# A change to a kernel

A Trainium2 kernel in Tile for eight cores. Each change is traced through the code before it is run; then its result is given, and at the end why.

## The inputs

From the reference program:

~~~python
D_MODEL = 1024
BATCH = 1
SEQ = 512
DEPTH = 2
GRID_W = 64
CTX_LEN = 256
N_MIXERS = 2
N_SSD_LAYERS = (DEPTH + 1) // 2
N_POOL_LAYERS = DEPTH // 2
EPS = 1e-6
SSD_D_INNER = 2 * D_MODEL
SSD_HEAD_DIM = 64
SSD_HEADS = SSD_D_INNER // SSD_HEAD_DIM
SSD_GROUPS = 8
SSD_HPG = SSD_HEADS // SSD_GROUPS
SSD_STATE = 128
SSD_CONV = 5
SSD_CHUNK = 128
SSD_BC_DIM = SSD_GROUPS * SSD_STATE
SSD_CONV_DIM = SSD_D_INNER + 2 * SSD_BC_DIM
SSD_IN_DIM = SSD_D_INNER + SSD_CONV_DIM + 2 * SSD_HEADS
POOL_WINDOWS = (2, 4, 8, 16)
POOL_GROUPS = len(POOL_WINDOWS)
POOL_GROUP_DIM = D_MODEL // POOL_GROUPS
PEER_HEADS = 8
PEER_NKEYS = 128
PEER_EXPERTS = PEER_NKEYS * PEER_NKEYS
PEER_DKEY = 256
PEER_HALF = PEER_DKEY // 2
PEER_TOPK = 16
PEER_BLOCK = 128
kernel_name = 'hybrid_ssd_pool_peer_dit'
~~~

The reference program's inputs, by name, type and shape, before any split over the cores:

~~~text
x: bfloat16 [1, 512, 1024]
c: bfloat16 [1, 1024]
ctx: bfloat16 [1, 256, 1024]
c_ctx: bfloat16 [1024]
mod_w: bfloat16 [2, 1024, 6144]
mod_b: bfloat16 [2, 6144]
norm_w: bfloat16 [2, 2, 1024]
ssd_in_w: bfloat16 [1, 1024, 6208]
ssd_conv_w: bfloat16 [1, 5, 4096]
ssd_conv_b: bfloat16 [1, 4096]
ssd_dt_bias: bfloat16 [1, 2, 32]
ssd_a_log: bfloat16 [1, 2, 32]
ssd_d: bfloat16 [1, 32]
ssd_norm_w: bfloat16 [1, 2048]
ssd_out_w: bfloat16 [1, 2048, 1024]
pool_w: bfloat16 [1, 4, 256, 256]
pool_scale: bfloat16 [1, 1024]
peer_q_w: bfloat16 [2, 1024, 2048]
peer_keys: bfloat16 [2, 8, 2, 128, 128]
peer_u: bfloat16 [2, 16384, 1024]
peer_v: bfloat16 [2, 16384, 1024]
final_norm_w: bfloat16 [1024]
~~~

## The kernel

This version passes the check below. Parts that the changes do not touch are left out, as marked.

~~~python
import numpy as np
import ml_dtypes
import concourse.bass as bass
from concourse import mybir
# ... lines 5 to 10 stand in the diff
RG = [list(range(8))]
EPS = 1e-6
ds = bass.ds
NPB = ml_dtypes.bfloat16
# ... lines 15 to 17 left out
def _consts():
    ident = np.eye(128, dtype=np.float32)
    iota = np.tile(np.arange(128, dtype=np.float32)[None], (128, 1))
    s = np.arange(128)[:, None]
# ... lines 22 to 40 stand in the diff
    for g, k in enumerate((2, 4, 8, 16)):
        lo = k // 2
        hi = k - 1 - lo
        def win(n):
            m = np.zeros((n, n), np.float32)
            for t in range(n):
                a, b = max(t - lo, 0), min(t + hi + 1, n)
                m[t, a:b] = 1.0 / (b - a)
            return m
        rw, cw = win(8), win(64)
# ... lines 51 to 57 stand in the diff
    if dbg is None:
# ... lines 59 to 66 stand in the diff
    x, ctx = ins["x"], ins["ctx"]
    cp = tc.sbuf_pool(name="const", bufs=1)
    wp = tc.sbuf_pool(name="wts", bufs=1)
    pp = tc.psum_pool(name="ps", bufs=1)
    with cp as cpool, wp as wpool, pp as psum:
        def mm_ps(shape=(128, 512), dt=F32, tag="mm", bufs=4):
            return psum.tile(list(shape), dt, name=tag, tag=tag, bufs=bufs)
        def tp_ps(shape, dt=BF):
# ... lines 75 to 131 stand in the diff
                    T.matmul(me_ps[:, c, :], lhsT=mw0[:, c, k, :], rhs=scb[:, :, k], start=(k == 0), stop=(k == 7))
            me = cpool.tile([128, 4], F32, name="me")
            V.tensor_tensor(out=me[:].rearrange("p (c v) -> p c v", v=2), in0=me_ps[:],
                            in1=vc[:, 48:50].unsqueeze(2).to_broadcast([128, 2, 2]), op=OP.add)
            with tc.collective(replica_groups=RG, shared_outs=[mallc[:]], sems=1) as cc:
# ... lines 137 to 150 stand in the diff
                (rv,) = cc.sems
                inc = cc.remote_dma_broadcast_einops(mall[:], ml_sb[:], remote_sem=rv, repeat="R p f -> S p R f")
                cc.wait_inc(rv, inc, acquire=[mall[:]])
        def mcol(l, c):
# ... lines 155 to 161 stand in the diff
        V.tensor_copy(xT[:], xo_ps[:])
        UT = wpool.tile([128, 8, 2048], BF, name="UT")
        KT = wpool.tile([128, 16, 128], BF, name="KT")
        W = {}
        def load_v(l):
            VW = wpool.tile([128, 16, 1024], BF, name="VW", tag="QV")
            W["V"] = VW
            vv = ins["peer_v"][l].rearrange("(e p) d -> p e d", p=128)
            for j in range(4):
                SY.dma_start(out=VW[:, j * 4:(j + 1) * 4, :], in_=vv[:, j * 4:(j + 1) * 4, :])
        def load_peer(l):
            kn = wpool.tile([128, 16, 128], BF, name="kn")
            SY.dma_start(out=kn[:], in_=ins["peer_keys"][l].rearrange("h k n c -> n (h k) c"))
            QW = wpool.tile([128, 8, 2048], BF, name="QW", tag="QV")
            W["Q"] = QW
            SY.dma_start(out=QW[:], in_=ins["peer_q_w"][l].rearrange("(k p) n -> p k n", p=128))
            for j in range(2):
                kp = tp_ps([128, 8, 128])
                for i in range(8):
                    T.transpose(kp[:, i, :], kn[:, j * 8 + i, :], identb)
                S.copy(KT[:, j * 8:(j + 1) * 8, :], kp[:])
            uv = ins["peer_u"][l].rearrange("(e p) d -> p e d", p=128)
            for e in range(16):
                un = wpool.tile([128, 1024], BF, name="un", bufs=3)
                SY.dma_start(out=un[:], in_=uv[:, e, :])
                up = tp_ps([128, 8, 128])
                for k in range(8):
                    T.transpose(up[:, k, :], un[:, k * 128:(k + 1) * 128], identb)
                if e % 2 == 0:
# ... lines 191 to 207 stand in the diff
                V.tensor_tensor(out=hx[:], in0=hx[:], in1=vc[:, 32:40].unsqueeze(2).to_broadcast([128, 8, 64]), op=OP.mult)
                hb = pool.tile([128, 8, 64], BF, name="hb")
                V.tensor_copy(hb[:], hx[:])
                return hb, hx
            gs = pool.tile([128, 8], F32, name="gs")
            V.scalar_tensor_tensor(out=gs[:], in0=mcol(l, scale_c), scalar=1.0, in1=nw(l, n), op0=OP.add, op1=OP.mult)
            V.tensor_tensor(out=hx[:], in0=hx[:], in1=gs[:].unsqueeze(2).to_broadcast([128, 8, 64]), op=OP.mult)
            hb = pool.tile([128, 8, 64], BF, name="hb")
            shb = mcol(l, shift_c).unsqueeze(2).to_broadcast([128, 8, 64])
            if want_f32:
                V.tensor_tensor(out=hx[:], in0=hx[:], in1=shb, op=OP.add)
                V.tensor_copy(hb[:], hx[:])
            else:
                V.tensor_tensor(out=hb[:], in0=hx[:], in1=shb, op=OP.add)
            return hb, hx
        with tc.sbuf_pool(name="ssd", bufs=1) as sp:
            hvf = sp.tile([8, 4], F32, name="hvf")
            cc_ = sp.tile([8, 768], F32, name="cc_")
            ub = sp.tile([8, 512], BF, name="ub")
# ... lines 227 to 229 left out
            cctx = sp.tile([128, 3, 256], BF, name="cctx")
            sz = sp.tile([128, 2, 512], BF, name="sz")
            with tc.sbuf_pool(name="ssdb", bufs=1) as sb:
# ... lines 233 to 262 stand in the diff
                    V.scalar_tensor_tensor(out=gsc[:], in0=mallc[:, :, 3], scalar=1.0, in1=nw(0, 0), op0=OP.add, op1=OP.mult)
# ... lines 264 to 272 stand in the diff
                for (o, n) in ((0, 512), (512, 256)):
                    dp = mm_ps()
                    for k in range(8):
                        T.matmul(dp[0:8, 0:n], lhsT=iwdt[:, k].rearrange("p d h -> p (d h)"), rhs=hT[:, k, o:o + n],
                                 start=(k == 0), stop=(k == 7))
                    V.tensor_scalar(dtr[:, o:o + n], dp[0:8, 0:n], hvf[:, 0:1], None, OP.add)
                e1 = sb.tile([8, 768], F32, name="e1")
                S.activation(e1[:], dtr[:], AF.Abs)
                S.activation(e1[:], e1[:], AF.Exp, scale=-1.0)
                S.activation(e1[:], e1[:], AF.Ln, bias=1.0)
                dt = sb.tile([8, 768], F32, name="dt")
                V.scalar_tensor_tensor(out=dt[:], in0=dtr[:], scalar=0.0, in1=e1[:], op0=OP.max, op1=OP.add)
                ac = sb.tile([8, 1], F32, name="ac")
# ... lines 286 to 303 stand in the diff
                S.activation(w6[:], w6[:], AF.Exp)
                V.tensor_tensor(out=w6[:], in0=w6[:], in1=dt[:].rearrange("p (c l) -> p c l", l=128), op=OP.mult)
                u4 = sb.tile([8, 4, 128], F32, name="u4")
                V.tensor_tensor(out=u4[:], in0=tu[:, 0:4].unsqueeze(2).to_broadcast([8, 4, 128]), in1=c6[:, 0:4], op=OP.add)
                S.activation(ub[:], u4[:].rearrange("p c l -> p (c l)"), AF.Exp)
                et = sb.tile([8, 6], F32, name="et")
                S.activation(et[:], tot[:], AF.Exp)
# ... lines 311 to 317 stand in the diff
                T.matmul(eb_ps[:], lhsT=one8[:], rhs=etd[:].rearrange("p a b -> p (a b)"), start=True, stop=True)
                V.tensor_copy(etb[:].rearrange("p a b -> p (a b)"), eb_ps[:])
                dw_ps = sm_ps([128, 2, 6, 8])
                for c in range(6):
                    T.transpose(dw_ps[:, 0, c, :], dt[:, c * 128:(c + 1) * 128], identf[0:8, 0:8])
                    T.transpose(dw_ps[:, 1, c, :], w6[:, c, :], identf[0:8, 0:8])
                V.tensor_copy(dwt[:], dw_ps[:])
                dbg("dwt", dwt[:])
                diag = sb.tile([128, 20, 128], BF, name="diag")
                for i in range(20):
                    V.tensor_scalar(diag[:, i, :], identb, vc[:, 64 + i:65 + i], None, OP.mult)
                px = sb.tile([128, 4, 516], BF, name="px")
                pc = sb.tile([128, 3, 260], BF, name="pc")
                V.memset(px[:, :, 0:2], 0.0)
                V.memset(px[:, :, 514:516], 0.0)
                V.memset(pc[:, :, 0:2], 0.0)
                V.memset(pc[:, :, 258:260], 0.0)
                for m in range(4):
                    col = 256 + m * 128
                    p1 = mm_ps()
                    for k in range(8):
                        T.matmul(p1[:], lhsT=iw[:, k, col:col + 128], rhs=hT[:, k, 0:512], start=(k == 0), stop=(k == 7))
                    V.tensor_copy(px[:, m, 2:514], p1[:])
                    if m < 3:
                        p2 = mm_ps()
                        for k in range(8):
                            T.matmul(p2[:, 0:256], lhsT=iw[:, k, col:col + 128], rhs=hT[:, k, 512:768], start=(k == 0), stop=(k == 7))
# ... lines 345 to 356 stand in the diff
                    for k in range(8):
                        T.matmul(p1[:], lhsT=iw[:, k, m * 128:(m + 1) * 128], rhs=hT[:, k, 0:512], start=(k == 0), stop=(k == 7))
                    S.activation(sz[:, m, :], p1[:], AF.Silu)
# ... lines 360 to 365 stand in the diff
                for c in range(6):
                    src = cx[:, :, c * 128:(c + 1) * 128] if c < 4 else cctx[:, :, (c - 4) * 128:(c - 3) * 128]
                    tpx = tp_ps([128, 3, 128])
                    for m in range(3):
                        T.transpose(tpx[:, m, :], src[:, m, :], identb)
                    S.copy(bt[:, c, :], tpx[:, 2, :])
                    xin = tpx[:, 0:2, :].rearrange("p a b -> p (a b)").rearrange("p (h q) -> p h q", h=4)
                    for d in range(2):
                        if c < 4:
                            V.tensor_tensor(out=xd[:, c, d, :].rearrange("p (h q) -> p h q", h=4), in0=xin,
                                            in1=dwt[:, 0, c, d * 4:d * 4 + 4].unsqueeze(2).to_broadcast([128, 4, 64]), op=OP.mult)
                        V.tensor_tensor(out=xw[:, c, d, :].rearrange("p (h q) -> p h q", h=4), in0=xin,
                                        in1=dwt[:, 1, c, d * 4:d * 4 + 4].unsqueeze(2).to_broadcast([128, 4, 64]), op=OP.mult)
                sin = sd.tile([128, 2, 4, 256], BF, name="sin")
                for d in range(2):
                    order = [4, 5, 0, 1, 2, 3] if d == 0 else [5, 4, 3, 2, 1, 0]
                    st = sd.tile([128, 256], F32, name="st", bufs=2)
                    for i, c in enumerate(order):
# ... lines 384 to 387 left out
                        s_ps = mm_ps()
# ... lines 389 to 391 left out
                        else:
                            V.tensor_tensor(out=st[:].rearrange("p (h q) -> p h q", h=4), in0=st[:].rearrange("p (h q) -> p h q", h=4),
                                            in1=etb[:, d * 4:d * 4 + 4, c].unsqueeze(2).to_broadcast([128, 4, 64]), op=OP.mult)
                            V.tensor_tensor(out=st[:], in0=st[:], in1=s_ps[:, 0:256], op=OP.add)
                gt_ps = mm_ps()
                for c in range(4):
                    T.matmul(gt_ps[:, c * 128:(c + 1) * 128], lhsT=cx[:, 2, c * 128:(c + 1) * 128],
# ... lines 399 to 429 stand in the diff
                vsq = sd.tile([128, 2, 512], BF, name="vsq")
                ow = sd.tile([128, 2, 1024], BF, name="ow")
                SY.dma_start(out=ow[:], in_=ins["ssd_out_w"][0].rearrange("(a p) n -> p a n", p=128)[:, ds(pid * 2, 2), :])
                for j in range(2):
                    V.tensor_scalar(ow[:, j, :], ow[:, j, :], vc[:, 84 + j:85 + j], None, OP.mult)
                for j in range(2):
                    y_ps = mm_ps()
# ... lines 437 to 446 left out
                    yv = sd.tile([128, 512], F32, name="yv", bufs=2)
                    V.scalar_tensor_tensor(out=yv[:], in0=cx[:, j, :], scalar=dcol[:, j:j + 1], in1=y_ps[:], op0=OP.mult, op1=OP.add)
                    V.tensor_tensor(out=vb[:, j, :], in0=yv[:], in1=sz[:, j, :], op=OP.mult)
                    S.activation(vsq[:, j, :], vb[:, j, :], AF.Square)
                dbg("vb", vb[:])
                ys = sd.tile([128, 8, 9, 64], BF, name="ys")
                yr = sd.tile([128, 8, 9, 64], BF, name="yr")
                for n in range(9):
                    o_ps = mm_ps()
                    for j in range(2):
                        T.matmul(o_ps[:], lhsT=onesb if n == 8 else ow[:, j, n * 128:(n + 1) * 128],
# ... lines 458 to 468 left out
                    cc.wait_inc(rv, inc, acquire=[yr[:]])
                red = mm_ps()
                red2 = sm_ps([128, 64])
# ... lines 472 to 481 stand in the diff
                V.tensor_tensor(out=yo[:], in0=yo[:], in1=mcol(0, 2).unsqueeze(2).to_broadcast([128, 8, 64]), op=OP.mult)
# ... lines 483 to 488 stand in the diff
                dbg("hh%d" % l, hb[:])
                ha = sp.tile([128, 8, 8, 64], BF, name="ha")
                with tc.collective(replica_groups=RG, shared_outs=[ha[:]], sems=1) as cc:
                    (rv,) = cc.sems
                    inc = cc.remote_dma_broadcast_einops(ha[:].rearrange("p r k t -> p r (k t)"), hb[:].rearrange("p k t -> p (k t)"),
                                                         remote_sem=rv, repeat="R p f -> S p R f")
                    cc.wait_inc(rv, inc, acquire=[ha[:]])
                qT = sp.tile([128, 16, 64], BF, name="qT")
                for j in range(2):
                    qp = mm_ps()
# ... lines 499 to 506 left out
                for half in range(2):
                    sps = mm_ps()
                    for hq in range(4):
                        for hh in range(2):
                            s_ = (hh * 4 + hq) * 2 + half
                            T.matmul(sps[hh * 64:hh * 64 + 64, hq * 128:(hq + 1) * 128], lhsT=qT[:, s_, :], rhs=KT[:, s_, :],
# ... lines 513 to 518 stand in the diff
                    tmp = sp.tile([128, 128], F32, name="tmp", bufs=2)
                    V.max(out=tv[:, s_, 0:8], in_=sc_[:, s_, :])
                    V.max_index(out=ti[:, s_, 0:8], in_max=tv[:, s_, 0:8], in_values=sc_[:, s_, :])
# ... lines 522 to 527 left out
                V.tensor_tensor(out=cand[:], in0=tv[:, 0:4, :].unsqueeze(3).to_broadcast([128, 4, 16, 16]),
                                in1=tv[:, 4:8, :].unsqueeze(2).to_broadcast([128, 4, 16, 16]), op=OP.add)
                top = sp.tile([128, 4, 16], F32, name="top")
                pos = sp.tile([128, 4, 16], U32, name="pos")
                for q in range(4):
                    cq = cand[:, q].rearrange("p a b -> p (a b)")
                    tmp2 = sp.tile([128, 256], F32, name="tmp2", bufs=2)
# ... lines 535 to 541 left out
                V.tensor_tensor(out=ex[:], in0=top[:], in1=top[:, :, 0:1].to_broadcast([128, 4, 16]), op=OP.subtract)
                S.activation(ex[:], ex[:], AF.Exp)
                zz = sp.tile([128, 4], F32, name="zz")
                V.tensor_reduce(out=zz[:], in_=ex[:], axis=AX.X, op=OP.add)
                V.reciprocal(out=zz[:], in_=zz[:])
                V.tensor_tensor(out=pk[:, 2], in0=ex[:], in1=zz[:].unsqueeze(2).to_broadcast([128, 4, 16]), op=OP.mult)
# ... lines 548 to 553 left out
                for w in range(2):
                    E_ = V if w == 0 else G
                    eq = sp.tile([128, 64, 16], F32, name="eq%d" % w)
                    V.tensor_tensor(out=eq[:], in0=paf[:, w, :].unsqueeze(2).to_broadcast([128, 64, 16]),
                                     in1=iotab[:, 0:16].unsqueeze(1).to_broadcast([128, 64, 16]), op=OP.is_equal)
                    eq4 = eq[:].rearrange("p (q k) a -> p q k a", q=4)
                    E_.tensor_tensor(out=eq4, in0=eq4, in1=tif[:, w * 4:w * 4 + 4, :].unsqueeze(2).to_broadcast([128, 4, 16, 16]), op=OP.mult)
                    ii = sp.tile([128, 64], F32, name="ii%d" % w)
                    V.tensor_reduce(out=ii[:], in_=eq[:], axis=AX.X, op=OP.add)
                    V.tensor_copy(pk[:, w].rearrange("p a b -> p (a b)"), ii[:])
                tk_ps = sm_ps([128, 3, 64])
                for w in range(3):
# ... lines 566 to 587 stand in the diff
                    (rv,) = cc.sems
                    inc = cc.remote_dma_broadcast_einops(gr[:].rearrange("p r a t -> p r (a t)"),
                                                         gs[:].rearrange("p (s a) t -> p s (a t)", s=8),
# ... lines 591 to 602 stand in the diff
                ys = sp.tile([128, 8, 8, 64], BF, name="ysp", tag="b1")
                yr = sp.tile([128, 8, 8, 64], BF, name="yrp", tag="b2")
                for n in range(8):
                    yp = mm_ps()
                    for e in range(16):
                        T.matmul(yp[:], lhsT=W["V"][:, e, n * 128:(n + 1) * 128], rhs=ga[:, e, :], start=(e == 0), stop=(e == 15))
# ... lines 609 to 618 left out
                red = mm_ps()
                for R in range(8):
                    T.matmul(red[:], lhsT=identb, rhs=yr[:, R].rearrange("p n t -> p (n t)"), start=(R == 0), stop=(R == 7))
                dbg("p%d" % l, red[:])
                yo = sp.tile([128, 8, 64], F32, name="yop")
                V.tensor_tensor(out=yo[:], in0=red[:].rearrange("p (n t) -> p n t", n=8),
                                in1=mcol(l, 5).unsqueeze(2).to_broadcast([128, 8, 64]), op=OP.mult)
                V.tensor_tensor(out=xT[:], in0=xT[:], in1=yo[:], op=OP.add)
# ... lines 627 to 629 left out
        with tc.sbuf_pool(name="pool", bufs=1) as sp:
            ptw = sp.tile([64, 4, 8, 64], BF, name="ptw")
            S.dma_start(out=ptw[:].rearrange("p a b c -> p (a b c)"), in_=pt_d[ds(pid, 1), :, :].rearrange("o a b -> (o a) b"))
            pw = sp.tile([128, 4, 2, 256], BF, name="pw")
            S.dma_start(out=pw[:], in_=ins["pool_w"][0].rearrange("g (a p) d -> p g a d", p=128))
            hb, hx = rms_mod(1, 0, sp, 0, 1, want_f32=True)
            hp = tp_ps([64, 1024])
            for k in range(8):
                T.transpose(hp[:, k * 128:(k + 1) * 128], hb[:, k, :], identb)
            ho = sp.tile([64, 1024], BF, name="ho")
            V.tensor_copy(ho[:], hp[:])
            hall = sp.tile([64, 8, 1024], BF, name="hall")
            with tc.collective(replica_groups=RG, shared_outs=[hall[:]], sems=1) as cc:
                (rv,) = cc.sems
                inc = cc.remote_dma_broadcast_einops(hall[:], ho[:], remote_sem=rv, repeat="R p f -> S p R f")
                cc.wait_inc(rv, inc, acquire=[hall[:]])
            pps = mm_ps()
# ... lines 647 to 651 left out
            V.tensor_tensor(out=pT[:], in0=pps[:].rearrange("p (k t) -> p k t", k=8), in1=hx[:], op=OP.subtract)
# ... lines 653 to 666 left out
        with tc.sbuf_pool(name="fin", bufs=1) as sp:
# ... lines 668 to 674 left out
            with tc.collective(replica_groups=RG, shared_outs=[fa[:]], sems=1) as cc:
                (rv,) = cc.sems
                inc = cc.remote_dma_broadcast_einops(fa[:], fo[:], remote_sem=rv, repeat="R p f -> S p R f")
# ... lines 678 to 681 left out
~~~

## The check

Each version is built for the chip and then run in the instruction-level simulator with its race detector on. The run must end, and the outputs must be finite and agree with the reference within bounds. A version can fail by a data race, a semaphore race, a deadlock, NaN or inf, wrong values, a read of memory that it has not written, or a refusal by the build. The simulator fills memory that was never written with NaN and refuses most reads of bytes that still belong to an earlier tile. Tile gives a tile its slot at its first write; tiles of one tag take their slots in the order in which the code first writes them, while other ready work may be reordered; a deadlock over slots is found when the kernel is built. The race detector takes semaphore waits and drains, with what follows from them, as order. Queue order serves between TensorE's matmuls and transposes, except in the row-tile case below; on another engine it does not order a compute instruction's write after an earlier compute instruction's read, whatever the distance. It also counts as data races, when nothing orders them, two engines on one PSUM bank and 32-partition quadrant, reads included; two matmuls from different row tiles of one tiling mode into one bank and quadrant; and two Pool instructions in which different Q7 cores both read or both write the same 16 partitions, the cores being counted from each operand's start partition. A wait on an engine's compute instruction covers its earlier compute instructions. Most reads of SBUF or PSUM bytes last written under another tensor's name are refused, padding included.

## Change 1, to the kernel above

~~~diff
--- before.py
+++ after.py
@@ -5,6 +5,7 @@
 BF = mybir.dt.bfloat16
 F32 = mybir.dt.float32
 U32 = mybir.dt.uint32
+I32 = mybir.dt.int32
 AF = mybir.ActivationFunctionType
 OP = mybir.AluOpType
 AX = mybir.AxisListType
@@ -22,19 +23,24 @@
     l = np.arange(128)[None]
     mf = np.where(s <= l, 0.0, -1e30).astype(np.float32)
     mb = np.where(s >= l, 0.0, -1e30).astype(np.float32)
-    cb = np.concatenate([ident, iota, np.tile(mf, (1, 4)), np.tile(mb, (1, 4)), np.ones((128, 128), np.float32)], 1)
-    cf = np.zeros((128, 2048), np.float32)
+    sel = np.zeros((128, 8, 128), np.float32)
+    for r in range(8):
+        for b in (0, 32, 64):
+            sel[b + r, r, :] = 1.0
+    sel = sel.reshape(128, 1024)
+    sel4 = np.zeros((128, 256), np.float32)
+    for h in range(4):
+        sel4[h, h * 64:(h + 1) * 64] = 1.0
+    iot = np.tile(np.repeat(np.arange(128, dtype=np.float32), 16)[None], (128, 1))
+    cb = np.concatenate([ident, np.ones((128, 128), np.float32), iota], 1)
+    cb2 = np.concatenate([mf, mb, sel, -sel, sel4], 1)
+    cf = np.zeros((128, 144), np.float32)
     cf[:, 0:128] = ident
-    for r in range(8):
-        cf[r, 128 + r * 128:128 + (r + 1) * 128] = 1.0
-    for h in range(4):
-        cf[h, 1152 + h * 64:1152 + (h + 1) * 64] = 1.0
-    cf[0:4, 1408] = 1.0
-    cf[4:8, 1408] = -1.0
-    cf[4:8, 1409] = 1.0
-    cf[0:4, 1410] = 1.0
-    cf[4:8, 1411] = 1.0
-    cf[:, 1412] = -0.5
+    cf[0:4, 128] = 1.0
+    cf[4:8, 128] = -1.0
+    cf[4:8, 129] = 1.0
+    cf[0:4, 130] = 1.0
+    cf[4:8, 131] = 1.0
     rs = np.ones(768, np.float32)
     rs[::128] = 0.0
     pt = np.zeros((8, 64, 4, 8, 64), np.float32)
@@ -51,7 +57,7 @@
         for r in range(8):
             for R in range(8):
                 pt[r, :, g, R, :] = rw[r, R] * cw.T
-    return cb.astype(NPB), cf, rs, pt.reshape(8, 64, 2048).astype(NPB)
+    return cb.astype(NPB), cb2.astype(NPB), iot.astype(NPB), cf, rs, pt.reshape(8, 64, 2048).astype(NPB)
 def _body(tc, ins, outs, dbg=None):
     nc = tc.nc
     V, S, G, T, SY = nc.vector, nc.scalar, nc.gpsimd, nc.tensor, nc.sync
@@ -59,8 +65,10 @@
         def dbg(*a):
             pass
     pid = nc.partition_id()
-    cb_np, cf_np, rs_np, pt_np = _consts()
+    cb_np, cb2_np, iot_np, cf_np, rs_np, pt_np = _consts()
     cb_d = nc.inline_tensor(cb_np, name="k_cb")
+    cb2_d = nc.inline_tensor(cb2_np, name="k_cb2")
+    iot_d = nc.inline_tensor(iot_np, name="k_iot")
     cf_d = nc.inline_tensor(cf_np, name="k_cf")
     rs_d = nc.inline_tensor(np.tile(rs_np[None], (8, 1)), name="k_rs")
     pt_d = nc.inline_tensor(pt_np, name="k_pt")
@@ -75,57 +83,71 @@
             return psum.tile(list(shape), dt, name="tp", tag="tp", bufs=2)
         def sm_ps(shape, dt=F32):
             return psum.tile(list(shape), dt, name="sm", tag="sm", bufs=2)
-        cb = cpool.tile([128, 1408], BF, name="cb")
-        cf = cpool.tile([128, 2048], F32, name="cf")
+        cb = cpool.tile([128, 384], BF, name="cb")
+        cf = cpool.tile([128, 144], F32, name="cf")
+        identb = cb[:, 0:128]
+        onesb = cb[:, 128:256]
+        iotab = cb[:, 256:384]
+        identf = cf[:, 0:128]
         SY.dma_start(out=cb[:], in_=cb_d[:, :])
-        SY.dma_start(out=cf[:], in_=cf_d[:, :])
-        identb = cb[:, 0:128]
-        iotab = cb[:, 128:256]
-        maskf = cb[:, 256:768]
-        maskb = cb[:, 768:1280]
-        onesb = cb[:, 1280:1408]
-        identf = cf[:, 0:128]
         crow = cpool.tile([16, 128], BF, name="crow")
-        SY.dma_start(out=crow[0:8, :], in_=ins["c"][0, :].rearrange("(a p) -> a p", p=128))
-        SY.dma_start(out=crow[8:16, :], in_=ins["c_ctx"][:].rearrange("(a p) -> a p", p=128))
+        S.dma_start(out=crow[0:8, :], in_=ins["c"][0, :].rearrange("(a p) -> a p", p=128))
+        S.dma_start(out=crow[8:16, :], in_=ins["c_ctx"][:].rearrange("(a p) -> a p", p=128))
+        mwv = ins["mod_w"].rearrange("l (k p) (c j) -> p l k c j", p=128, c=6)
+        mw0 = cpool.tile([128, 2, 8, 128], BF, name="mw0")
+        S.dma_start(out=mw0[:, 0], in_=mwv[:, 0, :, 0, ds(pid * 128, 128)])
+        SY.dma_start(out=mw0[:, 1], in_=mwv[:, 0, :, 1, ds(pid * 128, 128)])
         vrow = cpool.tile([96, 128], BF, name="vrow")
-        SY.dma_start(out=vrow[0:32, :], in_=ins["norm_w"].rearrange("l n (a p) -> (l n a) p", p=128))
-        SY.dma_start(out=vrow[32:40, :], in_=ins["final_norm_w"].rearrange("(a p) -> a p", p=128))
-        SY.dma_start(out=vrow[40:48, :], in_=ins["pool_scale"].rearrange("o (a p) -> (o a) p", p=128))
-        SY.dma_start(out=vrow[48:60, :], in_=ins["mod_b"].rearrange("l (c j) -> (l c) j", c=6)[:, ds(pid * 128, 128)])
+        G.dma_start(out=vrow[48:60, :], in_=ins["mod_b"].rearrange("l (c j) -> (l c) j", c=6)[:, ds(pid * 128, 128)])
+        G.dma_start(out=vrow[0:32, :], in_=ins["norm_w"].rearrange("l n (a p) -> (l n a) p", p=128))
+        G.dma_start(out=vrow[32:40, :], in_=ins["final_norm_w"].rearrange("(a p) -> a p", p=128))
+        G.dma_start(out=vrow[40:48, :], in_=ins["pool_scale"].rearrange("o (a p) -> (o a) p", p=128))
         cbias = ins["ssd_conv_b"].rearrange("o (a p) -> (o a) p", p=128)
-        SY.dma_start(out=vrow[60:62, :], in_=cbias[ds(pid * 2, 2), :])
-        SY.dma_start(out=vrow[62:63, :], in_=cbias[ds(pid + 16, 1), :])
-        SY.dma_start(out=vrow[63:64, :], in_=cbias[ds(pid + 24, 1), :])
         cw = ins["ssd_conv_w"].rearrange("o k (a p) -> (o k) a p", p=128)
-        for k in range(5):
-            SY.dma_start(out=vrow[64 + 4 * k:66 + 4 * k, :], in_=cw[k, ds(pid * 2, 2), :])
-            SY.dma_start(out=vrow[66 + 4 * k:67 + 4 * k, :], in_=cw[k, ds(pid + 16, 1), :])
-            SY.dma_start(out=vrow[67 + 4 * k:68 + 4 * k, :], in_=cw[k, ds(pid + 24, 1), :])
-        SY.dma_start(out=vrow[84:86, :], in_=ins["ssd_norm_w"].rearrange("o (a p) -> (o a) p", p=128)[ds(pid * 2, 2), :])
+        offs = [pid * 2, pid * 2 + 1, pid + 16, pid + 24]
+        G.dma_start(out=vrow[60:62, :], in_=cbias[ds(pid * 2, 2), :])
+        for m in range(4):
+            if m >= 2:
+                G.dma_start(out=vrow[60 + m:61 + m, :], in_=cbias[ds(offs[m], 1), :])
+            G.dma_start(out=vrow[64 + 5 * m:69 + 5 * m, :], in_=cw[:, ds(offs[m], 1), :].rearrange("k a p -> (k a) p"))
+        G.dma_start(out=vrow[84:86, :], in_=ins["ssd_norm_w"].rearrange("o (a p) -> (o a) p", p=128)[ds(pid * 2, 2), :])
         hv = cpool.tile([8, 4], BF, name="hv")
         for d in range(2):
-            SY.dma_start(out=hv[4 * d:4 * d + 4, 0:1], in_=ins["ssd_dt_bias"][0, d, ds(pid * 4, 4)].unsqueeze(1))
-            SY.dma_start(out=hv[4 * d:4 * d + 4, 1:2], in_=ins["ssd_a_log"][0, d, ds(pid * 4, 4)].unsqueeze(1))
-            SY.dma_start(out=hv[4 * d:4 * d + 4, 2:3], in_=ins["ssd_d"][0, ds(pid * 4, 4)].unsqueeze(1))
+            G.dma_start(out=hv[4 * d:4 * d + 4, 0:1], in_=ins["ssd_dt_bias"][0, d, ds(pid * 4, 4)].unsqueeze(1))
+            G.dma_start(out=hv[4 * d:4 * d + 4, 1:2], in_=ins["ssd_a_log"][0, d, ds(pid * 4, 4)].unsqueeze(1))
+        G.dma_start(out=hv[0:4, 2:3], in_=ins["ssd_d"][0, ds(pid * 4, 4)].unsqueeze(1))
+        def rsqrt(pool, ap, scale, shape, tg):
+            m_ = pool.tile(shape, F32, name="rq_m" + tg)
+            y_ = pool.tile(shape, F32, name="rq_y" + tg)
+            t_ = pool.tile(shape, F32, name="rq_t" + tg)
+            V.tensor_scalar(m_[:], ap, scale, EPS, OP.mult, OP.add)
+            V.tensor_scalar(t_[:].bitcast(I32), m_[:].bitcast(I32), 1, None, OP.arith_shift_right)
+            V.tensor_scalar(y_[:].bitcast(I32), t_[:].bitcast(I32), -1.0, float(0x5F3759DF), OP.mult, OP.add)
+            for _ in range(3):
+                V.tensor_tensor(out=t_[:], in0=y_[:], in1=y_[:], op=OP.mult)
+                V.scalar_tensor_tensor(out=t_[:], in0=t_[:], scalar=-0.5, in1=m_[:], op0=OP.mult, op1=OP.mult)
+                V.scalar_tensor_tensor(out=y_[:], in0=t_[:], scalar=1.5, in1=y_[:], op0=OP.add, op1=OP.mult)
+            return y_
+        cb2 = cpool.tile([128, 2560], BF, name="cb2")
+        iot = cpool.tile([128, 128, 16], BF, name="iot")
+        rsm = cpool.tile([8, 768], F32, name="rsm")
+        mask2 = (cb2[:, 0:128], cb2[:, 128:256])
+        selw = cb2[:, 256:1280]
+        nsel = cb2[:, 1280:2304]
+        sel4 = cb2[:, 2304:2560]
         sc_t = tp_ps([128, 16])
         T.transpose(sc_t[:], crow[:], identb[0:16, 0:16])
         scb = cpool.tile([128, 2, 8], BF, name="scb")
         S.activation(scb[:].rearrange("p a b -> p (a b)"), sc_t[:], AF.Silu)
         vt = tp_ps([128, 96])
-        V.memset(vrow[64:96, :], 0.0) if False else None
         T.transpose(vt[:, 0:86], vrow[0:86, :], identb[0:86, 0:86])
         vc = cpool.tile([128, 86], F32, name="vc")
         V.tensor_copy(vc[:], vt[:, 0:86])
         def nw(l, n):
             return vc[:, (l * 2 + n) * 8:(l * 2 + n) * 8 + 8]
-        mwv = ins["mod_w"].rearrange("l (k p) (c j) -> p l k c j", p=128, c=6)
         mall = cpool.tile([128, 8, 12], F32, name="mall")
         mallc = cpool.tile([128, 8, 4], F32, name="mallc")
-        with tc.sbuf_pool(name="modp", bufs=1) as mp:
-            mw0 = mp.tile([128, 2, 8, 128], BF, name="mw0")
-            for c in range(2):
-                S.dma_start(out=mw0[:, c], in_=mwv[:, 0, :, c, ds(pid * 128, 128)])
+        if True:
             me_ps = sm_ps([128, 2, 2])
             for c in range(2):
                 for k in range(8):
@@ -137,14 +159,16 @@
                 (rv,) = cc.sems
                 inc = cc.remote_dma_broadcast_einops(mallc[:], me[:], remote_sem=rv, repeat="R p f -> S p R f")
                 cc.wait_inc(rv, inc, acquire=[mallc[:]])
+        def mod_rest():
+            mwt = wpool.tile([128, 10, 8, 128], BF, name="mwt", tag="QV")
+            for j in range(2, 12):
+                l, c = divmod(j, 6)
+                SY.dma_start(out=mwt[:, j - 2], in_=mwv[:, l, :, c, ds(pid * 128, 128)])
             m2_ps = sm_ps([128, 12])
             ml_sb = cpool.tile([128, 12], F32, name="ml_sb")
             for j in range(2, 12):
-                l, c = divmod(j, 6)
-                mwt = mp.tile([128, 8, 128], BF, name="mwt", bufs=3)
-                S.dma_start(out=mwt[:], in_=mwv[:, l, :, c, ds(pid * 128, 128)])
                 for k in range(8):
-                    T.matmul(m2_ps[:, j:j + 1], lhsT=mwt[:, k, :], rhs=scb[:, 0, k:k + 1], start=(k == 0), stop=(k == 7))
+                    T.matmul(m2_ps[:, j:j + 1], lhsT=mwt[:, j - 2, k, :], rhs=scb[:, 0, k:k + 1], start=(k == 0), stop=(k == 7))
             V.memset(ml_sb[:, 0:2], 0.0)
             V.tensor_tensor(out=ml_sb[:, 2:12], in0=m2_ps[:, 2:12], in1=vc[:, 50:60], op=OP.add)
             with tc.collective(replica_groups=RG, shared_outs=[mall[:]], sems=1) as cc:
@@ -155,7 +179,7 @@
             return mall[:, :, l * 6 + c]
         xT = cpool.tile([128, 8, 64], F32, name="xT")
         xo = cpool.tile([64, 1024], BF, name="xo")
-        SY.dma_start(out=xo[:], in_=x[0, ds(pid * 64, 64), :])
+        G.dma_start(out=xo[:], in_=x[0, ds(pid * 64, 64), :])
         xo_ps = tp_ps([128, 8, 64])
         for k in range(8):
             T.transpose(xo_ps[:, k, :], xo[:, k * 128:(k + 1) * 128], identb[0:64, 0:64])
@@ -191,17 +215,13 @@
                     S.copy(UT[:, :, e * 128:(e + 1) * 128], up[:])
                 else:
                     V.tensor_copy(UT[:, :, e * 128:(e + 1) * 128], up[:])
-        mhalf = cf[:, 1412:1413]
         def rms_mod(l, n, pool, shift_c, scale_c, want_f32=False, name="h"):
             sq = pool.tile([128, 8, 64], BF, name="sq")
             S.activation(sq[:], xT[:], AF.Square)
             ss = sm_ps([128, 64])
             for k in range(8):
                 T.matmul(ss[:], lhsT=onesb, rhs=sq[:, k, :], start=(k == 0), stop=(k == 7))
-            r0 = pool.tile([128, 64], F32, name="r0")
-            V.tensor_scalar(r0[:], ss[:], 1.0 / 1024, EPS, OP.mult, OP.add)
-            rstd = pool.tile([128, 64], F32, name="rstd")
-            G.tensor_tensor(out=rstd[:], in0=r0[:], in1=mhalf.to_broadcast([128, 64]), op=OP.pow)
+            rstd = rsqrt(pool, ss[:], 1.0 / 1024, [128, 64], "a")
             hx = pool.tile([128, 8, 64], F32, name="hx")
             V.tensor_tensor(out=hx[:], in0=xT[:], in1=rstd[:].unsqueeze(1).to_broadcast([128, 8, 64]), op=OP.mult)
             if n is None:
@@ -233,30 +253,36 @@
                 iw = sb.tile([128, 8, 768], BF, name="iw")
                 iwd = sb.tile([128, 8, 64], BF, name="iwd")
                 wv = ins["ssd_in_w"][0].rearrange("(k p) n -> p k n", p=128)
-                SY.dma_start(out=iwd[:], in_=wv[:, :, 6144:6208])
-                SY.dma_start(out=iw[:, :, 256:512], in_=wv[:, :, ds(pid * 256 + 2048, 256)])
-                SY.dma_start(out=iw[:, :, 512:640], in_=wv[:, :, ds(pid * 128 + 4096, 128)])
-                SY.dma_start(out=iw[:, :, 640:768], in_=wv[:, :, ds(pid * 128 + 5120, 128)])
-                SY.dma_start(out=iw[:, :, 0:256], in_=wv[:, :, ds(pid * 256, 256)])
-                iwdt = sb.tile([128, 8, 2, 4], BF, name="iwdt")
-                V.tensor_copy(iwdt[:], iwd[:].rearrange("p k (d h) -> p k d h", d=2)[:, :, :, ds(pid * 4, 4)])
                 hT = sb.tile([128, 8, 768], BF, name="hT")
                 with tc.sbuf_pool(name="ssda", bufs=1) as sa:
-                    xn = []
+                    xin = sa.tile([128, 6, 1024], BF, name="xin")
+                    xv = x[0].rearrange("(a p) n -> p a n", p=128)
+                    SY.dma_start(out=xin[:, 0:2], in_=xv[:, 0:2])
+                    S.dma_start(out=xin[:, 2:4], in_=xv[:, 2:4])
+                    SY.dma_start(out=xin[:, 4:6], in_=ctx[0].rearrange("(a p) n -> p a n", p=128))
+                    S.dma_start(out=iwd[:], in_=wv[:, :, 6144:6208])
+                    SY.dma_start(out=cf[:], in_=cf_d[:, :])
+                    SY.dma_start(out=iw[:, :, 512:640], in_=wv[:, :, ds(pid * 128 + 4096, 128)])
+                    SY.dma_start(out=iw[:, :, 640:768], in_=wv[:, :, ds(pid * 128 + 5120, 128)])
+                    SY.dma_start(out=iw[:, :, 256:512], in_=wv[:, :, ds(pid * 256 + 2048, 256)])
+                    SY.dma_start(out=iw[:, :, 0:256], in_=wv[:, :, ds(pid * 256, 256)])
+                    SY.dma_start(out=cb2[:], in_=cb2_d[:, :])
+                    SY.dma_start(out=rsm[:], in_=rs_d[:, :])
+                    iwdt = sb.tile([128, 8, 2, 4], BF, name="iwdt")
+                    V.tensor_copy(iwdt[:], iwd[:].rearrange("p k (d h) -> p k d h", d=2)[:, :, :, ds(pid * 4, 4)])
+                    ssq = sb.tile([128, 6], F32, name="ssq")
+                    xn = sa.tile([128, 6, 1024], BF, name="xn")
                     for t in range(6):
-                        xt = sa.tile([128, 1024], BF, name="xt", bufs=6)
-                        src = x[0, t * 128:(t + 1) * 128, :] if t < 4 else ctx[0, (t - 4) * 128:(t - 3) * 128, :]
-                        S.dma_start(out=xt[:], in_=src)
                         sqd = sa.tile([128, 1024], BF, name="sqd", bufs=2)
-                        ssq = sb.tile([128, 1], F32, name="ssq", bufs=6)
-                        S.activation(sqd[:], xt[:], AF.Square, accum_out=ssq[:])
-                        r0 = sb.tile([128, 1], F32, name="r0s", bufs=6)
-                        V.tensor_scalar(r0[:], ssq[:], 1.0 / 1024, EPS, OP.mult, OP.add)
-                        rs = sb.tile([128, 1], F32, name="rss", bufs=6)
-                        G.tensor_tensor(out=rs[:], in0=r0[:], in1=mhalf, op=OP.pow)
-                        xnt = sa.tile([128, 1024], BF, name="xnt", bufs=6)
-                        V.tensor_scalar(xnt[:], xt[:], rs[:], None, OP.mult)
-                        xn.append(xnt)
+                        if t % 2 == 0:
+                            S.activation(sqd[:], xin[:, t], AF.Square, accum_out=ssq[:, t:t + 1])
+                        else:
+                            V.scalar_tensor_tensor(out=sqd[:], in0=xin[:, t], scalar=1.0, in1=xin[:, t],
+                                                   op0=OP.mult, op1=OP.mult, accum_out=ssq[:, t:t + 1])
+                    for (a, b) in ((0, 4), (4, 6)):
+                        rsx = rsqrt(sb, ssq[:, a:b], 1.0 / 1024, [128, b - a], "x%d" % a)
+                        for t in range(a, b):
+                            V.tensor_scalar(xn[:, t], xin[:, t], rsx[:, t - a:t - a + 1], None, OP.mult)
                     gsx = sb.tile([128, 8], F32, name="gsx")
                     V.scalar_tensor_tensor(out=gsx[:], in0=mallc[:, :, 2], scalar=1.0, in1=nw(0, 0), op0=OP.add, op1=OP.mult)
                     gsc = sb.tile([128, 8], F32, name="gsc")
@@ -264,9 +290,13 @@
                     for k in range(8):
                         hp = tp_ps([128, 768])
                         for t in range(6):
-                            T.transpose(hp[:, t * 128:(t + 1) * 128], xn[t][:, k * 128:(k + 1) * 128], identb)
-                        V.tensor_scalar(hT[:, k, 0:512], hp[:, 0:512], gsx[:, k:k + 1], mallc[:, k, 0:1], OP.mult, OP.add)
-                        S.activation(hT[:, k, 512:768], hp[:, 512:768], AF.Identity, bias=mallc[:, k, 1:2], scale=gsc[:, k:k + 1])
+                            T.transpose(hp[:, t * 128:(t + 1) * 128], xn[:, t, k * 128:(k + 1) * 128], identb)
+                        if k % 2:
+                            V.tensor_scalar(hT[:, k, 0:512], hp[:, 0:512], gsx[:, k:k + 1], mallc[:, k, 0:1], OP.mult, OP.add)
+                            S.activation(hT[:, k, 512:768], hp[:, 512:768], AF.Identity, bias=mallc[:, k, 1:2], scale=gsc[:, k:k + 1])
+                        else:
+                            S.activation(hT[:, k, 0:512], hp[:, 0:512], AF.Identity, bias=mallc[:, k, 0:1], scale=gsx[:, k:k + 1])
+                            V.tensor_scalar(hT[:, k, 512:768], hp[:, 512:768], gsc[:, k:k + 1], mallc[:, k, 1:2], OP.mult, OP.add)
                 dbg("hT", hT[:])
                 dtr = sb.tile([8, 768], F32, name="dtr")
                 V.tensor_copy(hvf[:, 0:3], hv[:, 0:3])
@@ -286,18 +316,16 @@
                 S.activation(ac[:], hvf[:, 1:2], AF.Exp)
                 av = sb.tile([8, 768], F32, name="av")
                 V.tensor_scalar(av[:], dt[:], ac[:], -1.0, OP.mult, OP.mult)
-                rsm = sb.tile([8, 768], F32, name="rsm")
-                SY.dma_start(out=rsm[:], in_=rs_d[:, :])
                 cs = sb.tile([8, 768], F32, name="cs")
                 V.tensor_tensor_scan(out=cs[:], data0=rsm[:], data1=av[:], initial=0.0, op0=OP.mult, op1=OP.add)
                 tot = sb.tile([8, 6], F32, name="tot")
                 V.tensor_copy(tot[:], cs[:].rearrange("p (c l) -> p c l", l=128)[:, :, 127])
-                V.tensor_scalar(av[:], av[:], cf[0:8, 1409:1410], None, OP.mult)
-                V.scalar_tensor_tensor(out=cc_[:], in0=cs[:], scalar=cf[0:8, 1408:1409], in1=av[:], op0=OP.mult, op1=OP.add)
+                V.tensor_scalar(av[:], av[:], cf[0:8, 129:130], None, OP.mult)
+                V.scalar_tensor_tensor(out=cc_[:], in0=cs[:], scalar=cf[0:8, 128:129], in1=av[:], op0=OP.mult, op1=OP.add)
                 tw = sb.tile([8, 6], F32, name="tw")
                 tu = sb.tile([8, 6], F32, name="tu")
-                V.tensor_scalar(tw[:], tot[:], cf[0:8, 1410:1411], None, OP.mult)
-                V.tensor_scalar(tu[:], tot[:], cf[0:8, 1411:1412], None, OP.mult)
+                V.tensor_scalar(tw[:], tot[:], cf[0:8, 130:131], None, OP.mult)
+                V.tensor_scalar(tu[:], tot[:], cf[0:8, 131:132], None, OP.mult)
                 w6 = sb.tile([8, 6, 128], F32, name="w6")
                 c6 = cc_[:].rearrange("p (c l) -> p c l", l=128)
                 V.tensor_tensor(out=w6[:], in0=tw[:].unsqueeze(2).to_broadcast([8, 6, 128]), in1=c6, op=OP.subtract)
@@ -311,7 +339,6 @@
                 etd = sb.tile([8, 8, 6], F32, name="etd")
                 V.tensor_tensor(out=etd[:], in0=et[:].unsqueeze(1).to_broadcast([8, 8, 6]),
                                 in1=identf[0:8, 0:8].unsqueeze(2).to_broadcast([8, 8, 6]), op=OP.mult)
-                onesf = cf[0:8, 128:1152]
                 one8 = sb.tile([8, 128], F32, name="one8")
                 V.memset(one8[:], 1.0)
                 eb_ps = sm_ps([128, 48])
@@ -345,12 +372,12 @@
                         S.copy(pc[:, m, 2:258], p2[:, 0:256])
                     p3 = mm_ps()
                     for k in range(5):
-                        T.matmul(p3[:], lhsT=diag[:, k * 4 + m, :], rhs=px[:, m, k:k + 512], start=(k == 0), stop=(k == 4))
+                        T.matmul(p3[:], lhsT=diag[:, m * 5 + k, :], rhs=px[:, m, k:k + 512], start=(k == 0), stop=(k == 4))
                     S.activation(cx[:, m, :], p3[:], AF.Silu, bias=vc[:, 60 + m:61 + m])
                     if m < 3:
                         p4 = mm_ps()
                         for k in range(5):
-                            T.matmul(p4[:, 0:256], lhsT=diag[:, k * 4 + m, :], rhs=pc[:, m, k:k + 256], start=(k == 0), stop=(k == 4))
+                            T.matmul(p4[:, 0:256], lhsT=diag[:, m * 5 + k, :], rhs=pc[:, m, k:k + 256], start=(k == 0), stop=(k == 4))
                         S.activation(cctx[:, m, :], p4[:, 0:256], AF.Silu, bias=vc[:, 60 + m:61 + m])
                 for m in range(2):
                     p1 = mm_ps()
@@ -360,6 +387,7 @@
                 dbg("cx", cx[:])
                 dbg("sz", sz[:])
             with tc.sbuf_pool(name="ssdd", bufs=1, reuse_waits="tile") as sd:
+                mod_rest()
                 xd = sd.tile([128, 4, 2, 256], BF, name="xd")
                 xw = sd.tile([128, 6, 2, 256], BF, name="xw")
                 bt = sd.tile([128, 6, 128], BF, name="bt")
@@ -399,31 +427,36 @@
                              rhs=cx[:, 3, c * 128:(c + 1) * 128], start=True, stop=True)
                 gt = sd.tile([128, 512], BF, name="gt")
                 S.copy(gt[:], gt_ps[:])
-                nsel = sd.tile([8, 1024], F32, name="nsel")
-                V.tensor_scalar(nsel[:], onesf, -1.0, None, OP.mult)
-                selb = sd.tile([8, 1024], BF, name="selb")
-                V.tensor_copy(selb[:], onesf)
+                csp = sd.tile([72, 512], BF, name="csp")
+                rem = sd.tile([8, 512], F32, name="rem", bufs=2)
+                G.memset(csp[:], 0.0)
+                V.tensor_copy(csp[0:8, :], cc_[:, 0:512])
+                V.tensor_tensor(out=rem[:], in0=cc_[:, 0:512], in1=csp[0:8, :], op=OP.subtract)
+                V.tensor_copy(csp[32:40, :], rem[:])
+                rem2 = sd.tile([8, 512], F32, name="rem", bufs=2)
+                hi2 = sd.tile([8, 512], BF, name="hi2")
+                V.tensor_copy(hi2[:], rem[:])
+                V.tensor_tensor(out=rem2[:], in0=rem[:], in1=hi2[:], op=OP.subtract)
+                V.tensor_copy(csp[64:72, :], rem2[:])
                 mt = sd.tile([128, 8, 512], BF, name="mt")
                 cu = sd.tile([128, 8, 512], BF, name="cu")
                 for r in range(8):
                     d_ps = mm_ps()
                     for c in range(4):
                         o = d_ps[:, c * 128:(c + 1) * 128]
-                        cl = cc_[:, c * 128:(c + 1) * 128]
-                        T.matmul(o, lhsT=onesf[:, r * 128:(r + 1) * 128], rhs=cl, start=True, stop=False)
-                        T.matmul(o, lhsT=cl, rhs=nsel[:, r * 128:(r + 1) * 128], start=False, stop=False)
-                        T.matmul(o, lhsT=identb, rhs=(maskf if r < 4 else maskb)[:, 0:128], start=False, stop=True)
+                        cl = csp[:, c * 128:(c + 1) * 128]
+                        T.matmul(o, lhsT=selw[0:72, r * 128:(r + 1) * 128], rhs=cl, start=True, stop=False)
+                        T.matmul(o, lhsT=cl, rhs=nsel[0:72, r * 128:(r + 1) * 128], start=False, stop=False)
+                        T.matmul(o, lhsT=identb, rhs=mask2[r // 4], start=False, stop=True)
                     ee = sd.tile([128, 512], BF, name="ee", bufs=2)
                     S.activation(ee[:], d_ps[:], AF.Exp)
                     V.tensor_tensor(out=mt[:, r, :], in0=ee[:], in1=gt[:], op=OP.mult)
                     u_ps = mm_ps()
-                    T.matmul(u_ps[:], lhsT=selb[:, r * 128:(r + 1) * 128], rhs=ub[:], start=True, stop=True)
+                    T.matmul(u_ps[:], lhsT=selw[0:8, r * 128:(r + 1) * 128], rhs=ub[:], start=True, stop=True)
                     V.tensor_tensor(out=cu[:, r, :], in0=u_ps[:], in1=cx[:, 3, :], op=OP.mult)
                 dcol_ps = sm_ps([128, 2])
-                sel4 = sd.tile([4, 256], BF, name="sel4")
-                V.tensor_copy(sel4[:], cf[0:4, 1152:1408])
                 for j in range(2):
-                    T.matmul(dcol_ps[:, j:j + 1], lhsT=sel4[:, j * 128:(j + 1) * 128], rhs=hv[0:4, 2:3], start=True, stop=True)
+                    T.matmul(dcol_ps[:, j:j + 1], lhsT=sel4[0:4, j * 128:(j + 1) * 128], rhs=hv[0:4, 2:3], start=True, stop=True)
                 dcol = sd.tile([128, 2], F32, name="dcol")
                 V.tensor_copy(dcol[:], dcol_ps[:])
                 vb = sd.tile([128, 2, 512], BF, name="vb")
@@ -472,10 +505,7 @@
                 for R in range(8):
                     T.matmul(red[:], lhsT=identb, rhs=yr[:, R, 0:8, :].rearrange("p n t -> p (n t)"), start=(R == 0), stop=(R == 7))
                     T.matmul(red2[:], lhsT=identb, rhs=yr[:, R, 8, :], start=(R == 0), stop=(R == 7))
-                r0 = sd.tile([128, 64], F32, name="r0y")
-                V.tensor_scalar(r0[:], red2[:], 1.0 / 2048, EPS, OP.mult, OP.add)
-                rs = sd.tile([128, 64], F32, name="rsy")
-                G.tensor_tensor(out=rs[:], in0=r0[:], in1=mhalf.to_broadcast([128, 64]), op=OP.pow)
+                rs = rsqrt(sd, red2[:], 1.0 / 2048, [128, 64], "y")
                 yo = sd.tile([128, 8, 64], F32, name="yo")
                 V.tensor_tensor(out=yo[:], in0=red[:].rearrange("p (n t) -> p n t", n=8),
                                 in1=rs[:].unsqueeze(1).to_broadcast([128, 8, 64]), op=OP.mult)
@@ -483,6 +513,7 @@
                 V.tensor_tensor(out=xT[:], in0=xT[:], in1=yo[:], op=OP.add)
                 dbg("xa0", xT[:])
         load_peer(0)
+        SY.dma_start(out=iot[:].rearrange("p a b -> p (a b)"), in_=iot_d[:, :])
         def peer(l):
             with tc.sbuf_pool(name="peer%d" % l, bufs=1) as sp:
                 hb, hx = rms_mod(l, 1, sp, 3, 4)
@@ -513,6 +544,12 @@
                                      start=True, stop=True)
                     S.copy(sc_[:, half * 4:(half + 1) * 4, :].rearrange("p a b -> p (a b)"), sps[:])
                 dbg("s%d" % l, sc_[:])
+                ga = sp.tile([128, 16, 512], BF, name="ga")
+                for e in range(16):
+                    ap_ = mm_ps()
+                    for k in range(8):
+                        T.matmul(ap_[:], lhsT=UT[:, k, e * 128:(e + 1) * 128], rhs=ha[:, :, k, :], start=(k == 0), stop=(k == 7))
+                    S.activation(ga[:, e, :], ap_[:], AF.Gelu_apprx_tanh)
                 tv = sp.tile([128, 8, 16], F32, name="tv")
                 ti = sp.tile([128, 8, 16], U32, name="ti")
                 for s_ in range(8):
@@ -566,22 +603,22 @@
                     for hh in range(2):
                         T.matmul(tk_ps[hh * 64:hh * 64 + 64, w, :], lhsT=pk[:, w].rearrange("p a b -> p (a b)"),
                                  rhs=identb[:, hh * 64:hh * 64 + 64], start=True, stop=True)
-                tk = sp.tile([128, 3, 64], F32, name="tk")
+                tk = sp.tile([128, 3, 64], BF, name="tk")
                 V.tensor_copy(tk[:], tk_ps[:])
                 dbg("tk%d" % l, tk[:])
                 gs = sp.tile([128, 128, 64], BF, name="gs_", tag="b1")
                 gr = sp.tile([128, 8, 16, 64], BF, name="gr_", tag="b2")
                 for tb in range(4):
-                    o1 = sp.tile([128, 16, 128], BF, name="o1", bufs=2)
-                    o2 = sp.tile([128, 16, 128], BF, name="o2", bufs=2)
-                    for i in range(16):
-                        t = tb * 16 + i
-                        V.tensor_scalar(o1[:, i, :], iotab, tk[:, 0, t:t + 1], tk[:, 2, t:t + 1], OP.is_equal, OP.mult)
-                        V.tensor_scalar(o2[:, i, :], iotab, tk[:, 1, t:t + 1], None, OP.is_equal)
+                    o1 = sp.tile([128, 128, 16], BF, name="o1", bufs=2)
+                    o2 = sp.tile([128, 128, 16], BF, name="o2", bufs=2)
+                    tkc = lambda w: tk[:, w, tb * 16:(tb + 1) * 16].unsqueeze(1).to_broadcast([128, 128, 16])
+                    V.tensor_tensor(out=o2[:], in0=iot[:], in1=tkc(1), op=OP.is_equal)
+                    V.tensor_tensor(out=o1[:], in0=iot[:], in1=tkc(0), op=OP.is_equal)
+                    V.tensor_tensor(out=o1[:], in0=o1[:], in1=tkc(2), op=OP.mult)
                     for i4 in range(4):
                         gp = mm_ps()
                         for i in range(4):
-                            T.matmul(gp[:, i * 128:(i + 1) * 128], lhsT=o2[:, i4 * 4 + i, :], rhs=o1[:, i4 * 4 + i, :], start=True, stop=True)
+                            T.matmul(gp[:, i * 128:(i + 1) * 128], lhsT=o2[:, :, i4 * 4 + i], rhs=o1[:, :, i4 * 4 + i], start=True, stop=True)
                         t0 = tb * 16 + i4 * 4
                         S.copy(gs[:, :, t0:t0 + 4], gp[:].rearrange("p (t i) -> p i t", t=4))
                 with tc.collective(replica_groups=RG, shared_outs=[gr[:]], sems=1) as cc:
@@ -591,12 +628,6 @@
                                                          remote_sem=rv, rearrange="R P S F -> S P R F")
                     cc.wait_inc(rv, inc, acquire=[gr[:]])
                 dbg("gr%d" % l, gr[:])
-                ga = sp.tile([128, 16, 512], BF, name="ga")
-                for e in range(16):
-                    ap_ = mm_ps()
-                    for k in range(8):
-                        T.matmul(ap_[:], lhsT=UT[:, k, e * 128:(e + 1) * 128], rhs=ha[:, :, k, :], start=(k == 0), stop=(k == 7))
-                    S.activation(ga[:, e, :], ap_[:], AF.Gelu_apprx_tanh)
                 for e in range(16):
                     g3 = ga[:, e, :].rearrange("p (r t) -> p r t", r=8)
                     V.tensor_tensor(out=g3, in0=g3, in1=gr[:, :, e, :], op=OP.mult)
~~~

### Trace

1. Hunks in order.
- I32 is added.
- `_consts` is rebuilt: `cb` is 384 wide, the new `cb2` 2560, `iot` 2048, `cf` 144.
- Const loads move to other queues, and the vrow and hv loads are rewritten on `G`. `rsqrt` is new; `cb2`, `iot`, `rsm` and `mw0` are in cpool.
- `mod_rest` becomes a function using tag QV, called inside ssdd.
- `xo` loads through `G`. `rms_mod` uses `rsqrt`.
- The ssda loads become `xin`/`xn`/`ssq`, and hT evacuation alternates engines.
- cf columns shift from 1408.. to 128.., and `onesf` goes.
- `diag` is indexed m*5+k.
- nsel/selb are replaced by the split `csp` with 72 rows. `sel4` comes from cb2.
- The y norm uses `rsqrt`. `iot` is loaded after `load_peer(0)`. `ga` moves up.
- `tk` becomes BF, and o1/o2 become [128,128,16].

2. Constants. cb2 is 128+128+1024+1024+256 = 2560, matching the tile and the slices 0:128, 128:256, 256:1280, 1280:2304, 2304:2560. `iot` is repeat(arange(128),16) = 2048, viewed as [128,16], so element (i,t) is i. cf columns 128 to 131 carry the four old vectors of 1408 to 1411, and every printed reader is shifted to match. `_consts` returns six and six are unpacked. These agree.

3. vrow. Do the G loads cover rows 0 to 85? Rows 0:32, 32:40, 40:48, 48:60 and 60:62 are loaded; m=2 writes 62 and m=3 writes 63. Tap rows: m=0 64:69, m=1 69:74, m=2 74:79, m=3 79:84; then 84:86. The transpose reads `vrow[0:86, :]`, all written. Column 64+5m+k goes into diag[5m+k], and the matmul reads `diag[:, m * 5 + k, :]`. offs are 2pid, 2pid+1, pid+16, pid+24, as the old pieces. Consistent.

4. hv. The tile is [8,4]. The old loop wrote column 2 for d=0 (rows 0:4) and d=1 (rows 4:8). The new loop writes columns 0 and 1 for both d, and outside it stands `G.dma_start(out=hv[0:4, 2:3], ...)`. Rows 4:8 of column 2 have no writer now. Who reads them? The dcol matmul reads `hv[0:4, 2:3]`, which is written. But the unchanged line `V.tensor_copy(hvf[:, 0:3], hv[:, 0:3])` reads all eight rows of columns 0, 1 and 2. It therefore reads hv[4:8, 2:3], four bf16 elements that nothing has written. Could an omitted line fill them? The whole stretch from the hv allocation through its loads is printed, and no memset of hv stands there. Lines 227 to 229 lie among the sp tile allocations and are left out. So the copy reads never-written bytes. The printed readers of hvf use columns 0:1 and 1:2, so outputs need not become NaN, but the read itself is one the check names.

5. rsqrt. y0 comes from the shifted int bits: t = bits>>1, then -t + 0x5F3759DF. The Trainium skill says the Vector engine computes in fp32, integers being exact only below 2^24, so the seed is rounded by about 64 units in 1.6e9. That is a tiny relative error in the seed. Each of three Newton trips: t=y*y, t=(-0.5t)*m, y=(t+1.5)*y, which is the right form; the seed error of a few percent falls below 1e-6. The `rq_*` tiles carry a tg suffix, so x0, x4, a and y do not clash in a pool.

6. ssda. `xin` gets 0:2 by SY, 2:4 by S and 4:6 by SY: all six. ssq columns 0, 2, 4 come from S and 1, 3, 5 from V. rsqrt runs on 0:4, then 4:6, with index t-a: t=0→0, t=3→3, t=5→1. Two inputs from the same partitions in scalar_tensor_tensor start in one quadrant. hT: for k even, S takes x with bias mallc col 0 and scale gsx, and V takes ctx with gsc and col 1; for k odd, the reverse. The pairs match the former ones.

7. mod_rest. mwt is 10*8*128*2 = 20 KiB in tag QV, whose other tiles are 32 KiB. Its first write precedes the QW write in `load_peer(0)`, and its last reader is the j=11 matmul, with no dependence on QW. No cycle. mall is first read by `mcol(0, 2)` later in that block, after `cc.wait_inc`.

8. csp. `G.memset(csp[:], 0.0)` covers all 72 rows; V then fills 0:8, 32:40 and 64:72, all quadrant starts. hi = bf16(cc), mid = bf16(rem), low = bf16(rem - hi2). sel has ones at b+r for b in 0, 32, 64, so K=72 sums the three pieces; the second matmul subtracts them through -sel. Rows between are zero on both sides. `rem` has two buffers for rem and rem2, so rem stays live. The subtract's inputs cc_ and csp[0:8] both start at partition 0. For u_ps, selw[0:8] with ub[8,512] picks row r. Sound.

9. Peer part. tk holds indices up to 127, exact in bf16. `tkc(w)` broadcasts [128,16] to [128,128,16]; for tb=3 columns 48:64 are used. The matmul operand `o2[:, :, i4 * 4 + i]` is [128,128] with step 16, and the last index is 15. `iot` is loaded before `peer` runs. `ga` reads UT and ha, both complete by then, and keeps its own slot; the later multiply still follows gr's wait.

10. Space. cpool exchanges 2816+8192 bytes for 768+576+5120+4096+3072+4096, roughly 6.6 KiB more. ssdb drops rsm's 3 KiB and modp's pool goes. The full total cannot be formed from the printed lines, so nothing is concluded.

11. Weighing. The one certain fault, on every schedule, is the unchanged hv copy over rows whose second half of column 2 lost its load. It comes early, before the scan and convolution. It should be reported as a read of never-written memory; a NaN report for the copied values is the nearest alternative, and a pass would need the simulator to ignore a dead NaN column.

Verdict before the run: it reads memory that it has not written, or goes out of bounds (chance of passing: 10 in 100).

### Result

The version read memory that it had not written, or went out of bounds.

~~~text
concourse.bass_interp.WorkerFailure: Worker process crashed during simulation: 1 (exit code 1), 2 (exit code 1), 3 (exit code 1), 4 (exit code 1), 5 (exit code 1), 6 (exit code 1), 7 (exit code 1), 8 (exit code 1)
Worker 1 raised RuntimeError: Attempt to read data for sbuf tensor hv_132 (id: 11) accessed memory that's partially uninitialized
(The other workers' errors are in this exception's `raised`, and on stderr.)
~~~

## Trying a fix

Step 4 of the trace found this fault. The message names `hv_132`, the tile `hv`, as partially uninitialized: rows 4:8 of column 2 lack a load, and `V.tensor_copy(hvf[:, 0:3], hv[:, 0:3])` reads them. Every worker, 1 to 8, crashed. The copy needs only columns 0:2 for the printed readers.

~~~diff
--- before.py
+++ after.py
@@ -116,5 +116,6 @@
             G.dma_start(out=hv[4 * d:4 * d + 4, 0:1], in_=ins["ssd_dt_bias"][0, d, ds(pid * 4, 4)].unsqueeze(1))
             G.dma_start(out=hv[4 * d:4 * d + 4, 1:2], in_=ins["ssd_a_log"][0, d, ds(pid * 4, 4)].unsqueeze(1))
-        G.dma_start(out=hv[0:4, 2:3], in_=ins["ssd_d"][0, ds(pid * 4, 4)].unsqueeze(1))
+        for d in range(2):
+            G.dma_start(out=hv[4 * d:4 * d + 4, 2:3], in_=ins["ssd_d"][0, ds(pid * 4, 4)].unsqueeze(1))
         def rsqrt(pool, ap, scale, shape, tg):
             m_ = pool.tile(shape, F32, name="rq_m" + tg)
~~~

Both halves of column 2 are loaded again, as before the change, so the copy of `hv[:, 0:3]` meets only written bytes, and any reader of `hvf` in a left-out line keeps its value. One small DMA on `G` is added and no space. The remaining risk is a second fault behind the early crash: the integer seed of `rsqrt`, the 72-row matmuls on `csp`, the bf16 `tk`, or a space total that the printed lines do not give. Chance of passing: 77 in 100.

The patched version passed the check.

The pass confirms that the second load of `ssd_d` was what `hv` lacked; the patched version was not run on a chip. It cures the fault and adds no order beyond the one extra load on `G`. It gives up the change's saving of that load. Narrowing the copy to columns 0:2 would serve the printed readers too. The remark on readers in left-out lines rests on lines not shown, and this run does not test it.

## Why change 1 failed

The deciding rule, that a read of bytes never written is refused, comes from the check. Before the change the loop `for d in range(2)` loaded `ssd_d` for both values of `d`, so all 8×3 = 24 elements that the copy reads had a writer; afterwards 8+8+4 = 20 had one.

On a chip (not run) the failing version's copy would carry four stale values into a column of `hvf` that no printed line reads, so the printed code gives no path from them to the outputs.

The trace in hindsight. Step 4 decided it: it set the shortened load `hv[0:4, 2:3]` against the old copy of columns 0 to 2 and found four elements without a writer. Steps 2, 3 and 10 hold on recount: 2560 columns of `cb2`, 86 vrow rows, and 17728 bytes against 11008, which is 6720 more or about 6.6 KiB.

The result settles the doubt in step 11, whether a dead column would be let through: it is refused at the read. Step 10 drew no conclusion on space; the failing version and the patched version both built. The patched version's pass shows no second fault that the check finds behind the first. Step 1 misdescribes two hunks, without effect on the verdict. The loads of `cb`, `cf` and `rsm` stay on `SY`; it is `crow`, one half of `mw0` and other input loads that change queue. The old tiles `nsel` and `selb` give way to slices of `cb2`, while `csp` takes the place of the float32 slices of `cc_` as the matmul operand.

To carry over. When a load is narrowed, check every reader of the tile, dead copies in unchanged lines included, element by element against the writes that remain.
